# Interleaved half-width projection jobs on the tensor engine where new activations arrive, with the weight preparation order on the pool engine

A Trainium2 kernel in raw Bass, reviewed for correctness before it was run.

## The reference

~~~python
import math
import jax, jax.numpy as jnp
from jax import lax
import numpy as np
D_MODEL = 1024
BATCH = 1
SEQ = 1024
DEPTH = 2
HEAD_DIM = 64
Q_HEADS = 8
KV_HEADS = 2
GROUP = Q_HEADS // KV_HEADS
ATTN_WIDTH = Q_HEADS * HEAD_DIM
KV_WIDTH = KV_HEADS * HEAD_DIM
WINDOW = 128
BLOCK = 128
POOL_WIDTH = D_MODEL - ATTN_WIDTH
POOL_WINDOWS = (2, 4, 8, 16)
POOL_GROUPS = len(POOL_WINDOWS)
POOL_GC = POOL_WIDTH // POOL_GROUPS
EVEN_IN = ATTN_WIDTH + 2 * KV_WIDTH + ATTN_WIDTH + POOL_WIDTH + POOL_WIDTH
EVEN_MIX = ATTN_WIDTH + POOL_WIDTH
CONV_WIDTH = D_MODEL
CONV_K = 31
ODD_IN = 3 * CONV_WIDTH
EPS = 1e-6
NEG = -1e30
N_EVEN = (DEPTH + 1) // 2
N_ODD = DEPTH // 2
def rms_norm(x, g):
    xf = x.astype(jnp.float32)
    y = xf * lax.rsqrt(jnp.mean(xf * xf, axis=-1, keepdims=True) + EPS)
    return (y * g.astype(jnp.float32)).astype(x.dtype)
def alibi_slopes(n):
    return jnp.exp2(-8.0 * jnp.arange(1, n + 1, dtype=jnp.float32) / n)
def sliding_window_attention(q, k, v, sinks):
    B, S, _ = q.shape
    nb = S // BLOCK
    q = q.reshape(B, nb, BLOCK, KV_HEADS, GROUP, HEAD_DIM)
    k = k.reshape(B, nb, BLOCK, KV_HEADS, HEAD_DIM)
    v = v.reshape(B, nb, BLOCK, KV_HEADS, HEAD_DIM)
    kpad = jnp.zeros_like(k[:, :1])
    vpad = jnp.zeros_like(v[:, :1])
    kk = jnp.concatenate([jnp.concatenate([kpad, k[:, :-1]], axis=1), k], axis=2)
    vv = jnp.concatenate([jnp.concatenate([vpad, v[:, :-1]], axis=1), v], axis=2)
    scores = jnp.einsum('bnqkgd,bnskd->bnkgqs', q, kk).astype(jnp.float32) * (HEAD_DIM ** -0.5)
    qi = jnp.arange(BLOCK)[:, None] + BLOCK
    sj = jnp.arange(2 * BLOCK)[None, :]
    dist = qi - sj
    key_pos = jnp.arange(nb)[:, None, None] * BLOCK + sj[None] - BLOCK
    valid = (dist >= 0)[None] & (dist < WINDOW)[None] & (key_pos >= 0)
    slopes = alibi_slopes(Q_HEADS).reshape(KV_HEADS, GROUP)
    bias = -slopes[:, :, None, None] * dist.astype(jnp.float32)
    scores = jnp.where(valid[None, :, None, None], scores + bias, NEG)
    sink = sinks.astype(jnp.float32).reshape(KV_HEADS, GROUP)[None, None, :, :, None, None]
    mx = jnp.maximum(jnp.max(scores, axis=-1, keepdims=True), sink)
    p = jnp.exp(scores - mx)
    p = p / (jnp.sum(p, axis=-1, keepdims=True) + jnp.exp(sink - mx))
    out = jnp.einsum('bnkgqs,bnskd->bnqkgd', p.astype(vv.dtype), vv)
    return out.reshape(B, S, ATTN_WIDTH)
def multiscale_pool(u, pool_w, pool_scale):
    B, S, _ = u.shape
    uf = u.astype(jnp.float32).reshape(B, S, POOL_GROUPS, POOL_GC)
    cs = jnp.concatenate([jnp.zeros_like(uf[:, :1]), jnp.cumsum(uf, axis=1)], axis=1)
    t = jnp.arange(S)[:, None]
    win = jnp.array(POOL_WINDOWS, dtype=jnp.int32)[None, :]
    lo = jnp.maximum(t + 1 - win, 0)
    cnt = (t + 1 - lo).astype(jnp.float32)
    lower = cs[:, lo, jnp.arange(POOL_GROUPS)[None, :]]
    pooled = (cs[:, 1:] - lower) / cnt[None, :, :, None] - uf
    y = jnp.einsum('bsgc,gcd->bsgd', pooled, pool_w.astype(jnp.float32))
    y = y * pool_scale.astype(jnp.float32).reshape(POOL_GROUPS, POOL_GC)
    return y.reshape(B, S, POOL_WIDTH).astype(u.dtype)
def even_mixer(h, w_in, sinks, pool_w, pool_scale, w_out):
    proj = h @ w_in
    splits = np.cumsum([ATTN_WIDTH, KV_WIDTH, KV_WIDTH, ATTN_WIDTH, POOL_WIDTH]).tolist()
    q, k, v, ga, u, gb = jnp.split(proj, splits, axis=-1)
    ya = sliding_window_attention(q, k, v, sinks).astype(h.dtype) * jax.nn.silu(ga)
    yb = multiscale_pool(u, pool_w, pool_scale) * jax.nn.silu(gb)
    return jnp.concatenate([ya, yb], axis=-1) @ w_out
def odd_mixer(h, w_in, dw_w, dw_b, ln_g, ln_b, w_out):
    proj = h @ w_in
    a, b, gate = jnp.split(proj, [CONV_WIDTH, 2 * CONV_WIDTH], axis=-1)
    glu = a * jax.nn.sigmoid(b)
    conv = lax.conv_general_dilated(
        glu, dw_w.astype(glu.dtype), window_strides=(1,), padding=[(CONV_K - 1, 0)],
        dimension_numbers=('NWC', 'WIO', 'NWC'), feature_group_count=CONV_WIDTH)
    cf = conv.astype(jnp.float32) + dw_b.astype(jnp.float32)
    mu = jnp.mean(cf, axis=-1, keepdims=True)
    var = jnp.mean(jnp.square(cf - mu), axis=-1, keepdims=True)
    cn = (cf - mu) * lax.rsqrt(var + EPS) * ln_g.astype(jnp.float32) + ln_b.astype(jnp.float32)
    y = jax.nn.silu(cn).astype(h.dtype) * jax.nn.silu(gate)
    return y @ w_out
def first_inputs(seed: int = 0) -> dict:
    key = jax.random.key(seed)
    ks = jax.random.split(key, 16)
    f32 = jnp.float32
    nrm = lambda k, shape, s: jax.random.normal(k, shape, f32) * s
    return {
        'x': nrm(ks[0], (BATCH, SEQ, D_MODEL), 1.0),
        'pre_norm': 1.0 + nrm(ks[1], (DEPTH, D_MODEL), 0.05),
        'post_norm': 1.0 + nrm(ks[2], (DEPTH, D_MODEL), 0.05),
        'a_w_in': nrm(ks[3], (N_EVEN, D_MODEL, EVEN_IN), D_MODEL ** -0.5),
        'a_sinks': nrm(ks[4], (N_EVEN, Q_HEADS), 0.5),
        'b_pool_w': nrm(ks[5], (N_EVEN, POOL_GROUPS, POOL_GC, POOL_GC), POOL_GC ** -0.5),
        'b_pool_scale': 1.0 + nrm(ks[6], (N_EVEN, POOL_WIDTH), 0.1),
        'ab_w_out': nrm(ks[7], (N_EVEN, EVEN_MIX, D_MODEL), EVEN_MIX ** -0.5),
        'c_w_in': nrm(ks[8], (N_ODD, D_MODEL, ODD_IN), D_MODEL ** -0.5),
        'c_dw_w': nrm(ks[9], (N_ODD, CONV_K, 1, CONV_WIDTH), CONV_K ** -0.5),
        'c_dw_b': nrm(ks[10], (N_ODD, CONV_WIDTH), 0.02),
        'c_ln_g': 1.0 + nrm(ks[11], (N_ODD, CONV_WIDTH), 0.05),
        'c_ln_b': nrm(ks[12], (N_ODD, CONV_WIDTH), 0.02),
        'c_w_out': nrm(ks[13], (N_ODD, CONV_WIDTH, D_MODEL), CONV_WIDTH ** -0.5),
    }
def first_block(x, pre_norm, post_norm, a_w_in, a_sinks, b_pool_w, b_pool_scale, ab_w_out,
              c_w_in, c_dw_w, c_dw_b, c_ln_g, c_ln_b, c_w_out):
    for layer in range(DEPTH):
        h = rms_norm(x, pre_norm[layer])
        if layer % 2 == 0:
            i = layer // 2
            y = even_mixer(h, a_w_in[i], a_sinks[i], b_pool_w[i], b_pool_scale[i], ab_w_out[i])
        else:
            i = layer // 2
            y = odd_mixer(h, c_w_in[i], c_dw_w[i], c_dw_b[i], c_ln_g[i], c_ln_b[i], c_w_out[i])
        x = x + rms_norm(y, post_norm[layer])
    return x
DEPTH_2 = 1
N_META = 16
D_MIX = D_MODEL
D_ATTN = D_MIX // 2
N_ATTN_HEADS = D_ATTN // HEAD_DIM
D_CONV = D_MIX - D_ATTN
N_CONV_GROUPS = D_CONV // HEAD_DIM
CONV_WIDTH_2 = 3
D_FF = 4 * D_MODEL
Q_BLOCK = 128
EPS_2 = 1e-5
NEG_INF = -1e30
D_IN_PROJ = 3 * D_ATTN + N_ATTN_HEADS + 3 * D_CONV
def rms_norm_2(x, g):
    xf = x.astype(jnp.float32)
    y = xf * lax.rsqrt(jnp.mean(xf * xf, axis=-1, keepdims=True) + EPS_2)
    return (y * g.astype(jnp.float32)).astype(x.dtype)
def head_rms_norm(y, n_groups, g):
    b, l, c = y.shape
    yf = y.astype(jnp.float32).reshape(b, l, n_groups, c // n_groups)
    yf = yf * lax.rsqrt(jnp.mean(yf * yf, axis=-1, keepdims=True) + EPS_2)
    return (yf.reshape(b, l, c) * g.astype(jnp.float32)).astype(y.dtype)
def forgetting_attention(q, k, v, log_f):
    L = q.shape[1]
    cum = jnp.cumsum(log_f.astype(jnp.float32), axis=1).transpose(0, 2, 1)
    scale = HEAD_DIM ** -0.5
    n_blocks = (L - N_META) // Q_BLOCK
    bounds = [(0, N_META)] + [(N_META + i * Q_BLOCK, N_META + (i + 1) * Q_BLOCK)
                              for i in range(n_blocks)]
    outs = []
    for lo, hi in bounds:
        qb, kb, vb = q[:, lo:hi], k[:, :hi], v[:, :hi]
        s = jnp.einsum('bqhd,bkhd->bhqk', qb, kb,
                       preferred_element_type=jnp.float32) * scale
        decay = cum[:, :, lo:hi, None] - cum[:, :, None, :hi]
        causal = jnp.arange(hi)[None, :] <= jnp.arange(lo, hi)[:, None]
        s = jnp.where(causal, s + decay, NEG_INF)
        p = jax.nn.softmax(s, axis=-1)
        outs.append(jnp.einsum('bhqk,bkhd->bqhd', p.astype(vb.dtype), vb))
    return jnp.concatenate(outs, axis=1)
def causal_depthwise_conv(u, w):
    L = u.shape[1]
    up = jnp.pad(u, ((0, 0), (CONV_WIDTH_2 - 1, 0), (0, 0)))
    y = w[0] * up[:, 0:L]
    for kk in range(1, CONV_WIDTH_2):
        y = y + w[kk] * up[:, kk:kk + L]
    return y
def second_inputs(seed: int = 0) -> dict:
    key = jax.random.key(seed)
    ks = jax.random.split(key, 14)
    f32 = jnp.float32
    x = jax.random.normal(ks[0], (BATCH, SEQ, D_MODEL), f32)
    meta_tokens = jax.random.normal(ks[1], (N_META, D_MODEL), f32)
    norm_mix_g = 1.0 + 0.02 * jax.random.normal(ks[2], (DEPTH_2, D_MODEL), f32)
    w_in = jax.random.normal(ks[3], (DEPTH_2, D_MODEL, D_IN_PROJ), f32) * D_MODEL ** -0.5
    b_f = (jnp.linspace(1.0, 6.0, N_ATTN_HEADS, dtype=f32)[None, :]
           + 0.1 * jax.random.normal(ks[4], (DEPTH_2, N_ATTN_HEADS), f32))
    conv_w = jax.random.normal(ks[5], (DEPTH_2, CONV_WIDTH_2, D_CONV), f32) * CONV_WIDTH_2 ** -0.5
    out_norm_g = 1.0 + 0.02 * jax.random.normal(ks[6], (DEPTH_2, D_MIX), f32)
    w_out = jax.random.normal(ks[7], (DEPTH_2, D_MIX, D_MODEL), f32) * D_MIX ** -0.5
    norm_mlp_g = 1.0 + 0.02 * jax.random.normal(ks[8], (DEPTH_2, D_MODEL), f32)
    w_ff1 = jax.random.normal(ks[9], (DEPTH_2, D_MODEL, D_FF), f32) * D_MODEL ** -0.5
    w_ff2 = jax.random.normal(ks[10], (DEPTH_2, D_FF, D_MODEL), f32) * D_FF ** -0.5
    final_norm_g = 1.0 + 0.02 * jax.random.normal(ks[11], (D_MODEL,), f32)
    return {"x": x, "meta_tokens": meta_tokens, "norm_mix_g": norm_mix_g, "w_in": w_in,
            "b_f": b_f, "conv_w": conv_w, "out_norm_g": out_norm_g, "w_out": w_out,
            "norm_mlp_g": norm_mlp_g, "w_ff1": w_ff1, "w_ff2": w_ff2,
            "final_norm_g": final_norm_g}
def second_block(x, meta_tokens, norm_mix_g, w_in, b_f, conv_w, out_norm_g, w_out,
              norm_mlp_g, w_ff1, w_ff2, final_norm_g):
    B = x.shape[0]
    meta = jnp.broadcast_to(meta_tokens.astype(x.dtype)[None], (B, N_META, D_MODEL))
    h = jnp.concatenate([meta, x], axis=1)
    L = h.shape[1]
    split_at = [D_ATTN, 2 * D_ATTN, 3 * D_ATTN, 3 * D_ATTN + N_ATTN_HEADS,
                3 * D_ATTN + N_ATTN_HEADS + D_CONV, 3 * D_ATTN + N_ATTN_HEADS + 2 * D_CONV]
    for layer in range(DEPTH_2):
        xn = rms_norm_2(h, norm_mix_g[layer])
        proj = jnp.einsum('bld,de->ble', xn, w_in[layer])
        q, k, v, f_logit, b_gate, c_gate, u = jnp.split(proj, split_at, axis=-1)
        log_f = jax.nn.log_sigmoid(f_logit.astype(jnp.float32) + b_f[layer].astype(jnp.float32))
        hs = (B, L, N_ATTN_HEADS, HEAD_DIM)
        y_attn = forgetting_attention(q.reshape(hs), k.reshape(hs), v.reshape(hs), log_f)
        y_attn = y_attn.reshape(B, L, D_ATTN)
        y_conv = b_gate * causal_depthwise_conv(c_gate * u, conv_w[layer].astype(u.dtype))
        y = jnp.concatenate([head_rms_norm(y_attn, N_ATTN_HEADS, out_norm_g[layer, :D_ATTN]),
                             head_rms_norm(y_conv, N_CONV_GROUPS, out_norm_g[layer, D_ATTN:])],
                            axis=-1)
        h = h + jnp.einsum('ble,ed->bld', y, w_out[layer])
        hn = rms_norm_2(h, norm_mlp_g[layer])
        a = jnp.square(jax.nn.relu(jnp.einsum('bld,df->blf', hn, w_ff1[layer])))
        h = h + jnp.einsum('blf,fd->bld', a, w_ff2[layer])
    h = rms_norm_2(h, final_norm_g)
    return h[:, N_META:]
def setup_inputs(seed=0):
    out = dict(first_inputs(seed))
    for name, value in second_inputs(seed + 1).items():
        if name != "x":
            out[name + "_2"] = value
    return out
def reference(
    x, pre_norm, post_norm, a_w_in, a_sinks, b_pool_w, b_pool_scale, ab_w_out, c_w_in, c_dw_w,
    c_dw_b, c_ln_g, c_ln_b, c_w_out, meta_tokens_2, norm_mix_g_2, w_in_2, b_f_2, conv_w_2,
    out_norm_g_2, w_out_2, norm_mlp_g_2, w_ff1_2, w_ff2_2, final_norm_g_2,
):
    x = first_block(
        x, pre_norm, post_norm, a_w_in, a_sinks, b_pool_w, b_pool_scale, ab_w_out, c_w_in,
        c_dw_w, c_dw_b, c_ln_g, c_ln_b, c_w_out,
    )
    return second_block(
        x, meta_tokens_2, norm_mix_g_2, w_in_2, b_f_2, conv_w_2, out_norm_g_2, w_out_2,
        norm_mlp_g_2, w_ff1_2, w_ff2_2, final_norm_g_2,
    )
_drawn_inputs = setup_inputs
def setup_inputs(seed=0):
    import zlib
    import numpy as np
    out = dict(_drawn_inputs(seed))
    spreads = {}
    factors = {'a_sinks': 3.003,
     'c_ln_b': 3.596,
     'norm_mix_g_2': 3.249,
     'out_norm_g_2': 40.784,
     'norm_mlp_g_2': 12.432,
     'final_norm_g_2': 19.163}
    for name, (base, spread) in spreads.items():
        noise = np.random.default_rng([zlib.crc32(name.encode()), seed]).standard_normal(out[name].shape)
        drawn = base * np.exp(spread * noise) if base else spread * noise
        out[name] = __import__('jax').numpy.asarray(drawn.astype(out[name].dtype))
    for name, factor in factors.items():
        out[name] = (out[name] * factor).astype(out[name].dtype)
    return out
~~~

## The kernel before

This version passed the check below.

Parts that the change does not touch are left out, as marked.

~~~python
from contextlib import ExitStack
import concourse.bass as bass
from concourse import mybir
ALU = mybir.AluOpType
ACT = mybir.ActivationFunctionType
AX = mybir.AxisListType
F32 = mybir.dt.float32
F32R = mybir.dt.float32r
BF16 = mybir.dt.bfloat16
I32 = mybir.dt.int32
P = 128
S = 1024
D = 1024
KD = D // P
NB = S // P
HALF = 512
HD = 64
HEADS = 8
GROUP = 4
META = 16
L = META + S
LP = 9 * P
MA = (META + HALF) // 2
DF = 4 * D
TAPS = 31
NEG = -1e30
WINDOWS = (2, 4, 8, 16)
EPS_A, EPS_B = 1e-6, 1e-5
QK_SCALE = HD ** -0.5
# ... lines 30 to 35 left out
C_MLP = C_OUT2 + KD
FG = 4
NG = DF // (FG * P)
C_END = C_MLP + 2 * NG * FG
Q0, K0, V0, U0, GB0, GA0 = 0, 4, 5, 6, 10, 14
OUT0, IN1, OUT1, IN2 = "out0", "in1", "out1", "in2"
N_A, N_B, N_G = "a", "b", "gate"
CONV_GROUPS = ((0, 1, 2, 3, 6, 7), (0, 1, 2, 3, 6, 7))
TAP_GROUPS = ((4, 0), (4, 1))
ADD_GROUP = 5
GLU_ORDER = (4, 5, 0, 1, 2, 3, 6, 7)
TAP_BATCH = (0, 6, 11, 16, 21, 26, TAPS)
ORDER0 = [*range(GB0), *range(GA0, GA0 + 4), *range(GB0, GA0)]
WORDER = [C_IN0 + n for n in ORDER0]
# ... lines 50 to 55 left out
P_GATEA = len(WORDER)
WORDER += [C_IN1 + 3 * g + 2 for g in range(KD)]
P_IN1C = len(WORDER)
LAST_GLU = [(g, n) for g in GLU_ORDER[5:] for n in (1, 0)]
# ... lines 60 to 63 left out
P_GATEB = len(WORDER)
# ... lines 65 to 69 left out
P_KA = len(WORDER)
# ... lines 71 to 73 left out
P_REST = len(WORDER)
REST = [*range(C_IN2 + 8, C_IN2 + 17), *range(C_IN2 + 21, C_IN2 + 25)]
# ... lines 76 to 79 left out
P_MLP = len(WORDER)
# ... lines 81 to 83 left out
NP = NG * FG // 2
WORDER += [FF1[0], FF1[2]]
P_END = len(WORDER)
EARLY = ((0, 1), (1, 1), (0, 2), (1, 2))
PRODUCTS = list(EARLY) + [(n, q) for n in range(2) for q in (5, 6, 7, 4, 3)]
PRODUCTS += [(n, q) for n in range(2, NP) for q in (1, 5, 6, 7, 2, 4, 3)]
MADE = {product: i + 1 for i, product in enumerate(PRODUCTS)}
U2, U3, C22, R22, C11, R11, C21, R21, C12, R12 = range(10)
TAKEN = [(0, t) for t in (U2, U3, C22, R22, C11, R11, C21, R21)] + [(1, C11), (1, R11), (0, C12), (0, R12)]
TAKEN += [(1, t) for t in (U2, U3, C22, R22, C21, R21, C12, R12)]
TAKEN += [(n, t) for n in range(2, NP) for t in (U2, U3, C22, R22, R11, C21, R21, C12, R12)]
TOOK = {taken: i + 1 for i, taken in enumerate(TAKEN)}
SQUARED = [(0, R22), (0, R11), (0, R21), (1, R11), (0, R12)] + [(1, t) for t in (R22, R21, R12)]
SQUARED += [(n, t) for n in range(2, NP) for t in (R22, R11, R21, R12)]
QUARTER = {R11: 0, R12: 1, R21: 2, R22: 3}
SUMS = [(i, k) for k in range(4) for i in (1, 3, 2, 4)]
HIGHS = [o for k in range(4) for o in ((0, k), (1, k), (0, k + 4))] + [(i, part) for i in (3, 2, 4) for part in range(2)]
LOWS = list(HIGHS)
W_LOWS = [(2, 0), (2, 1), (1, 2), (1, 3)] + [o for n in range(2, NP) for o in ((1, n), (2, n)) if o not in ((1, 2), (1, 3))]
W_LOWS += [(0, i) for i in range(4 * NG * FG)]
ORDER = (1, 5, 6, 7, 2, 4, 3)
PAIRED = ((1, 5), (6, 7), (2, 4), (3,))
NC = NG * FG
TILES = [(0, r) for r in range(7)]
TILES += [(c // FG + (c % FG > 0), r) for c in range(1, NC) for r in ((6,), (0, 1), (2, 3), (4, 5))[c % FG]
          if c // FG + (c % FG > 0) < NG]
COPIES = [(0, 2), (1, 2)] + [(n, 1) for n in range(NP)]
JOBS = [(OUT0, k, 0) for k in range(KD)] + [(OUT0, k, 1) for k in range(KD)]
# ... lines 112 to 121 left out
JOB = {job: n for n, job in enumerate(JOBS)}
ADDS = [P_IN1A + n for n in range(10, 16)] + [P_IN1B + n for n in range(10)] + [P_GATEA + n for n in range(8)]
# ... lines 124 to 129 left out
USE = {C_IN0 + n: USE0 + i for i, n in enumerate(ORDER0)}
USE.update({c: USE0 + 18 + n for n, c in enumerate(REST)})
USE.update({C_OUT2 + n: USE0 + 18 + len(REST) + n for n in range(KD)})
USE_MLP = USE0 + 18 + len(REST) + KD
X_IN0, X_OUT0, X_IN1, X_OUT1, X_IN2, X_MLP = 0, (8, 16), (24, 32), (40, 56), (48, 64), 72
G_PRE0, G_POST0, G_PRE1, G_POST1, G_DWB, G_LNG, G_LNB, G_MIX, G_OUTN, G_MLP = range(10)
NGAIN = 10
NW = 3
N_PRE0, N_MLP = range(2)
H_POST0, H_PRE1, H_LN, H_POST1, H_MIX = range(5)
LA = LB = 264
SQ_BANK = {(0, H_POST0): 6, (0, H_PRE1): 6, (0, H_LN): 6, (0, H_POST1): 5, (0, H_MIX): 5,
           (1, H_POST0): 5, (1, H_PRE1): 6, (1, H_LN): 7, (1, H_POST1): 7, (1, H_MIX): 7}
ADD_BANK = {(0, H_POST0): 7, (1, H_POST0): 7, (0, H_POST1): 6, (1, H_POST1): 4}
SCALED_BANKS = {(0, H_PRE1): (6, 7), (1, H_PRE1): (6, 7), (0, H_MIX): (5, 6), (1, H_MIX): (6, 7)}
GATED_BANKS = ((5, 6), (6, 7))
# ... lines 146 to 158 left out
def build(nc, x, meta, weights, gains, taps, pool_w, pool_scale, conv_w, b_f, sinks, final_g, out):
    with ExitStack() as ctx:
# ... lines 161 to 171 left out
        X = fixed("X", [P, KD, S])
        o_xh = top[0]
        o_xl = o_xh + KD * L * 4
        XHM = fixed("XHM", [P, KD, L], F32R)
        XLM = fixed("XLM", [P, KD, L], F32R)
        XH, XL = XHM[:, :, META:], XLM[:, :, META:]
        o_wl = top[0]
        WRAW = fixed("WRAW", [P, NW, D])
        WL = at("WL", [P, NW, D], o_wl, F32R)
        WH = fixed("WH", [P, NW, D], F32R)
        o_rb = top[0] + 4 * META
        RBM = fixed("RBM", [P, L])
        RB = RBM[:, META:]
        IDENT = fixed("IDENT", [P, P])
        GROUPS = fixed("GROUPS", [P, P])
        IDENTB = fixed("IDENTB", [P, P], BF16)
        MASKB = fixed("MASKB", [P, P], BF16)
        COLSEL = fixed("COLSEL", [P, 15])
        o_rowsel = top[0]
        ROWSEL = fixed("ROWSEL", [8, 8, P])
        GAINS = fixed("GAINS", [P, NGAIN, KD])
        PSCALE = fixed("PSCALE", [P, 4])
        CONVW = fixed("CONVW", [P, 4, 3])
        BF = fixed("BF", [8, 1])
        SINKS = fixed("SINKS", [P, HEADS])
        EPS = fixed("EPS", [P, 2])
        o_dist = top[0]
        DIST = fixed("DIST", [P, 2 * P])
        INVC = fixed("INVC", [P, 16])
        o_rt = top[0]
        RT = fixed("RT", [8, P])
        RR = fixed("RR", [8, P])
        SMALL = fixed("SMALL", [P, 96])
        area = top[0]
        assert area + 75904 <= nc.sbuf_usable_end, (area, nc.sbuf_usable_end)
        XTOK = at("XTOK", [P, NB, D], area)
        SQ = at("SQ", [P, 2, S], area + 61440)
        SSUM = at("SSUM", [P, S], area + 61440 + 8192)
        P0 = at("P0", [P, 18, S], area)
        PW = at("PW", [P, 4, P], area + 73728)
        VT0 = at("VT0", [P, NB, P], o_x)
        BIAS = at("BIAS", [P, HEADS, 2 * P], o_x + 4096)
# ... lines 214 to 216 left out
        PAD = [at(f"PAD{n}", [P, 16 + S], o_x + 14336 + 4160 * n) for n in range(2)]
        XD0 = nc.dram_tensor("x_kept0", (P, KD, S), F32, kind="Internal").ap()
        G1 = at("G1", [P, KD, TAPS - 1 + S], area)
        YG = at("YG", [P, KD, S], area + 33728)
        SQH = at("SQH", [P, 2, 2, HALF], area + 66496)
        SSUMH = (RBM[:, 0:HALF], RBM[:, HALF:S])
        RTH = (RT, RR)
        TAPW = at("TAPW", [P, KD, TAPS], area + 74688)
        ONES = at("ONES", [P, P], o_dist)
        XMT = G1[0:META, 1, TAPS - 1:]
        K2 = at("K2", [P, 4, L], area + 16896)
        KL2 = at("KL2", [P, 4, L], area + 16896, F32R)
        CU = G1[:, 0:4, 0:L]
        Q2 = at("Q2", [P, 4, S], area + 33536)
        QL2 = at("QL2", [P, 4, S], area + 33536, F32R)
        VF = [at(f"VF{n}", [P, L], area + 49920 + 4160 * n) for n in range(2)]
        T2 = [at(f"T2_{n}", [P, L], area + 49920 + 4160 * n) for n in range(2)]
        CUMH = at("CUMH", [8, L], area + 58240, F32R)
        CUML = at("CUML", [8, L], area + 54080, F32R)
        KH2 = at("KH2", [P, L], o_x + 27648, F32R)
        QH2 = at("QH2", [P, S], area + 49920, F32R)
        MXH = at("MXH", [8, P], o_rt, F32R)
        MXL = at("MXL", [8, P], o_rt + 512, F32R)
        o_m = (area + 58240, o_xh + 25600)
        KE = [[at(f"KE{r}{e}", [P, LP], o_m[r] + 4608 * e, F32R) for e in range(2)] for r in range(2)]
        QE = [[at(f"QE{r}{e}", [P, S], o_m[r] + 9216 + 4096 * e, F32R) for e in range(2)] for r in range(2)]
        o_s = (o_xh, o_xh + 12800)
        KK = [at(f"KK{e}", [P, LP], o_s[e], F32R) for e in range(2)]
        QQ = [at(f"QQ{e}", [P, S], o_s[e] + 4608, F32R) for e in range(2)]
        QM = [at("QM0", [P, S], o_rb, F32R), at("QM1", [P, S], o_s[1] + 8704, F32R)]
        VX = at("VX", [P, NB + 1, 4, 3 * HD], o_x)
# ... lines 248 to 251 left out
        HN = at("HN", [P, P], o_dist + 512, F32R)
        HSCALE = at("HSCALE", [P, 2], o_dist + 1024)
        YH = at("YH", [P, 4, L], area + 16896, F32R)
        YL = at("YL", [P, 4, S], area + 33536, F32R)
        CVH = at("CVH", [P, 4, S], o_xh + 49152, F32R)
        CVL = at("CVL", [P, 4, TAPS - 1 + S], area, F32R)[:, :, 0:L]
        XD = nc.dram_tensor("x_kept", (P, KD, S), F32, kind="Internal").ap()
        CUMD = nc.dram_tensor("cum_rows", (HEADS, 2, L), F32, kind="Internal").ap()
        XSH = at("XSH", [P, 4, HALF], o_xh, F32R)
        XSL = at("XSL", [P, 4, HALF], o_xh + 8192, F32R)
        XKH = at("XKH", [P, 4, S], o_xh + 16384, F32R)
        XKL = at("XKL", [P, 4, S], o_xh + 32768, F32R)
        XR = at("XR", [P, KD, S], o_x, F32R)
# ... lines 265 to 268 left out
        TS = {1: T1[:], 2: X[:, 0:4, 0:HALF], 3: T3[:], 4: X[:, 4:8, 0:HALF]}
        TL = {1: T1L[:], 2: XR[:, 0:4, 0:HALF], 3: T3L[:], 4: XR[:, 4:8, 0:HALF]}
        TH = {i: at(f"TH{i}", [P, 4, HALF], o, F32R)[:]
              for i, o in ((1, area + 58112), (2, area + 8192), (3, area + 16384), (4, o_xh + 57344))}
        STAGE = at("STAGE", [P, 4, HALF], area + 24576)
# ... lines 274 to 276 left out
        WS = (WS0[:], X[:, 0:4, HALF:])
        WSL = (WSL0[:], XR[:, 0:4, HALF:])
        WSH = (WSH0[:], XR[:, 4:8, HALF:])
# ... lines 280 to 283 left out
        TOUT = {2: at("TOUT2", [P, HALF], o_xh + 51200), 3: at("TOUT3", [P, HALF], o_xh + 53248),
# ... lines 285 to 287 left out
        AD = nc.dram_tensor("inner", (NG, 7, P, 2, HALF), F32, kind="Internal").ap()
        HKEPT = nc.dram_tensor("h_kept", (P, KD, S), F32, kind="Internal").ap()
        o_op = (o_xh, o_xh + 8192, area + 49920, area + 58112, area + 8192, area + 16384, area + 66304, o_xh + 16384,
                o_xh + 24576, o_xh + 32768, o_xh + 40960, area)
        OPR = [at(f"OPR{n}", [P, 2, HALF], o) for n, o in enumerate(o_op)]
        OPL = [at(f"OPL{n}", [P, 2, HALF], o, F32R) for n, o in enumerate(o_op)]
        OPH = [at(f"OPH{n}", [P, 2, HALF], o + 4096, F32R) for n, o in enumerate(o_op)]
        o_v = (area + 32768, area + 40960)
        VS = [at(f"VS{e}", [P, 4, 2, P], o) for e, o in enumerate(o_v)]
        VSL = [at(f"VSL{e}", [P, 4, 2, P], o, F32R) for e, o in enumerate(o_v)]
        VSH = [at(f"VSH{e}", [P, 4, 2, P], o + 4096, F32R) for e, o in enumerate(o_v)]
        o_acc = ([o_x + 4096 * n for n in range(4)], [o_x + 14336 + 4096 * n for n in range(4)],
                 [o_x + 28672, area + 24576, area + 28672, o_xh + 63488], [o_xh + 49152 + 4096 * n for n in range(4)])
        ACC = [[at(f"ACC{j}_{n}", [P, (S, S, S, HALF)[n]], o) for n, o in enumerate(o_acc[j])] for j in range(FG)]
        HT = [at(f"HT{n}", [P, HALF], o_rb + 2048 * n) for n in range(2)]
        GFIN = at("GFIN", [P, D], o_xh + 24576)
        OT = at("OT", [P, 4, D], o_xh + 28672)
        OSQ = at("OSQ", [P, D], o_xh + 45056)
        PS = ctx.enter_context(nc.psum_tensor("PS", [P, 8 * HALF], F32))
# ... lines 307 to 316 left out
        def sem(name):
            return ctx.enter_context(nc.semaphore(name))
# ... lines 319 to 435 left out
        I_C, I_B, I_F, I_V, I_K, I_Q = 0, 8, 12, 13, 17, 21
        UNITS0 = 2 * NB
        PAIRS = HEADS // 2
        UNITS2 = (((0,), (1,), (2, 3, 4)), ((0,), (1,), (2,), (3,), (4,), (5,), (6, 7, 8)))
        PER_HEAD = sum(len(half) for half in UNITS2)
        NU = HEADS * PER_HEAD
# ... lines 442 to 454 left out
        MAXES = {}
# ... lines 456 to 458 left out
        TURNS = {2 * PER_HEAD * (c - 1) + n: 2 * c + e for c in range(1, PAIRS) for e, n in ((0, 16), (1, 25))}
        W_DONE = [(psum_full, USE0 + c + 1) for c in range(P_OUT0[0])]
# ... lines 461 to 471 left out
        V = (C1[0], C2, C1[1])
# ... lines 473 to 488 left out
        BANKS = ({1: 2, 2: 2, 5: 4, 3: 4, 6: 5, 7: 6, 4: 6}, {1: 3, 2: 3, 5: 1, 3: 1, 6: 7, 7: 0, 4: 0})
# ... lines 490 to 492 left out
        LOW_BANK = 6
# ... lines 494 to 518 left out
        T_OUT = len(SUMS)
        H_OUT = len(SUMS) + 4 * NP
        S_OUT = 4 * NP
        TAKES = len(TAKEN)
# ... lines 523 to 528 left out
        def rows(t, halves=slice(0, 4)):
            return t[:, halves, :].rearrange("p a b -> p (a b)")
        def tokens(h):
            return slice(h * HALF, (h + 1) * HALF)
        def conv_out(h):
            return slice(0, HALF) if h == 0 else slice(TAPS - 1 + HALF, TAPS - 1 + S)
        def taps_of(h):
            return [*range(1, TAPS), 0] if h == 0 else list(range(TAPS))
        def ring(job):
            return bank(JOB[job] % 4)
        def wait_full(eng, job):
            eng.wait_ge(half_full, JOB[job] + 1)
        def wait_freed(eng, job):
            n = JOB[job]
            eng.wait_ge(bank_free[n % 4], n // 4 + 1)
        def freed_by(ins, job):
            ins.then_inc(bank_free[JOB[job] % 4], 1)
        def diagonal(b, n):
            n += 6 * (b % 2)
# ... lines 548 to 561 left out
        def _(sp):
            for b in range(NB):
                sp.dma_start(XTOK[:, b, :], x[b * P:(b + 1) * P, :]).then_inc(x_in[b], 16)
            def load(p):
                u = p % NW
                if p >= NW:
                    sp.wait_ge(*W_DONE[p - NW])
                sp.dma_start(WRAW[:, u, :], weights[WORDER[p]]).then_inc(w_in[u], 16)
            def keep_x(k):
                if k == 0:
                    sp.wait_ge(x_split, X_IN2[1] + KD)
                sp.dma_start(XD[:, k, :], X[:, k, :]).then_inc(x_kept, 16)
            def keep_cum():
# ... lines 575 to 618 left out
            for p in range(1, P_IN2B + 6):
                load(p)
                if 6 <= p < 10:
                    sp.wait_ge(squared, KD)
                    sp.wait_ge(x_split, X_IN0 + KD)
                    sp.dma_start(XD0[:, 2 * p - 12:2 * p - 10, :], X[:, 2 * p - 12:2 * p - 10, :]).then_inc(x_kept, 16)
                k = p - P_OUT0[0] - 3
# ... lines 626 to 703 left out
            def load_h(m):
# ... lines 705 to 710 left out
                t = 0 if n in (0, 2) else 1
                sp.dma_start(HT[t][:], HKEPT[:, 2 * j + e, tokens(half)]).then_inc(x_in[t], 16)
            made(NP - 2, 2)
            load_v(0)
# ... lines 715 to 760 left out
        def _(pool):
# ... lines 762 to 791 left out
            def high(p):
                u = p % NW
                if p >= NW:
                    pool.wait_ge(*W_DONE[p - NW])
                g.dma_start(WH[:, u, :], weights[WORDER[p]]).then_inc(w_hi[u], 16)
            def low(p):
                u, n = p % NW, p // NW + 1
                pool.wait_ge(w_in[u], 16 * n)
                pool.wait_ge(w_hi[u], 16 * n)
                g.tensor_tensor(WL[:, u, :], WRAW[:, u, :], WH[:, u, :].bitcast(F32), ALU.subtract)\
                    .then_inc(w_ready, 1)
            inited = Signal(sem_init)
            def init(ins):
# ... lines 805 to 844 left out
            BUILT = {P_IN1A + 4: (0,), P_IN1A + 6: (1,), P_IN1A + 11: (2,), P_IN1A + 13: (3,), P_IN1A + 15: (4,),
# ... lines 846 to 849 left out
            def high_c1(n):
                made(n - 2, 2)
                g.dma_start(WH[:, C1[n % 2], :], weights[FF1[2 * n]]).then_inc(w_hi[C1[n % 2]], 16)
            def low_c1(n):
                u = C1[n % 2]
                pool.wait_ge(w_in[u], c1_count(n))
                pool.wait_ge(w_hi[u], c1_count(n))
                g.tensor_tensor(WL[:, u, :], WRAW[:, u, :], WH[:, u, :].bitcast(F32), ALU.subtract)\
                    .then_inc(w_ready, 1)
            def high_c2(n):
                made(n - 2, 4)
                g.dma_start(c2_high(n), weights[FF1[2 * n + 1]][:, HALF:]).then_inc(w_hi[c2_slot(n)], 16)
            def low_c2(n):
                pool.wait_ge(w_hi[c2_slot(n)], c2_count(n))
                g.tensor_tensor(c2_low(n), c2_raw(n)[:, HALF:], c2_high(n).bitcast(F32), ALU.subtract)\
                    .then_inc(w_ready, 1)
            def sums(n):
                t, c2 = WS[n % 2], c2_raw(n)
# ... lines 868 to 871 left out
                    pool.wait_ge(t_sum, SUMS.index((3, 3)) + 1)
                g.tensor_tensor(t[:, 0, :], c2[:, 0:HALF], c2[:, HALF:], ALU.add).then_inc(ff_sum, 1)
                pool.wait_ge(sa_in[n % 2], 16 * (n // 2 + 1))
                made(n - 2, 6)
                pool.wait_ge(ff_sum, 4 * n + 1)
                g.tensor_tensor(t[:, 1, :], t[:, 0, :], t[:, 2, :], ALU.subtract).then_inc(ff_sum, 1)
                pool.wait_ge(ff_sum, 4 * n + 2)
                g.tensor_tensor(t[:, 2, :], t[:, 2, :], c2[:, 0:HALF], ALU.subtract).then_inc(ff_sum, 1)
                pool.wait_ge(s4_in[n % 2], 16 * (n // 2 + 1))
                g.tensor_tensor(t[:, 3, :], t[:, 3, :], t[:, 1, :], ALU.subtract).then_inc(ff_sum, 1)
                pool.wait_ge(ff_sum, 4 * n + 4)
            def low_sums(n):
                for i in range(2):
                    pool.wait_ge(ws_hi, 4 * n + 2 * i + 2)
                    two = slice(2 * i, 2 * i + 2)
                    g.tensor_tensor(WSL[n % 2][:, two, :], WS[n % 2][:, two, :], WSH[n % 2][:, two, :].bitcast(F32),
                                    ALU.subtract).then_inc(ws_ready, 1)
            for p in range(P_END):
                high(p)
                if p >= 1:
                    low(p - 1)
                for n, q in enumerate(ADDS):
                    if q == p:
                        add_tap(n)
                for b in BUILT.get(p, ()):
                    diagonals(b)
                if p == P_REST + 5:
                    pool.wait_ge(x_kept, 16 * (4 + KD))
                    g.memset(VX[:, :, :, HD:2 * HD], 1.0).then_inc(ext_init, 1)
                    pool.wait_ge(ext_init, 1)
                    init(g.memset(HN[:].bitcast(F32), 1.0 / HD))
                    for n in range(2):
                        own = slice(HD * n, HD * (n + 1))
                        other = slice(HD * (1 - n), HD * (2 - n))
                        init(g.memset(HSCALE[own, n:n + 1], 1.0))
                        init(g.memset(HSCALE[other, n:n + 1], EPS_B ** 0.5))
                if p == P_REST + 9:
                    pool.wait_ge(cum_kept, 32)
# ... lines 910 to 943 left out
            def high_v(i):
                if i >= 3:
                    pool.wait_ge(ff_made, made2(i - 3, 4))
                g.dma_start(WH[:, V[i % 3], :], weights[FF2[i]]).then_inc(w_hi[V[i % 3]], 16)
            def sums_v(i):
                u, e = V[i % 3], i % 2
# ... lines 950 to 967 left out
                g.tensor_tensor(WL[:, u, 0:HALF], WRAW[:, u, 0:HALF], WH[:, u, 0:HALF].bitcast(F32),
                                ALU.subtract).then_inc(w_ready, 1)
                for h in range(2):
                    two = slice(2 * h, 2 * h + 2)
                    pool.wait_ge(ws_hi, 4 * NP + 2 * i + h + 1)
                    g.tensor_tensor(VSL[e][:, two], VS[e][:, two], VSH[e][:, two].bitcast(F32),
                                    ALU.subtract).then_inc(w_ready, 1)
                g.tensor_tensor(low[:, 1, :, 1, :], raw[:, 1, :, 1, :], high[:, 1, :, 1, :].bitcast(F32),
                                ALU.subtract).then_inc(w_ready, 1)
            made(NP - 2, 2)
            high_v(0)
# ... lines 979 to 996 left out
        def _(pe):
            full = Signal(psum_full)
            def transposes_in():
                pe.wait_ge(consts, 2)
                for b in range(NB):
# ... lines 1002 to 1006 left out
                    full.by(last)
            def three(dst, wh, wl, xh, xl, first, last, cols=None):
                for n, (w, v) in enumerate(((wh, xh), (wh, xl), (wl, xh))):
                    for a, b in cols or ((0, HALF), (HALF, S)):
                        m = nc.tensor.matmul(dst[:, a:b], w, v[:, a:b], start=first and n == 0,
                                             stop=last and n == 2)
                return m
            def chunk(p, x_ready, meta=False, hooks=None):
                c = WORDER[p]
                u, use = p % NW, USE[c]
                pe.wait_ge(w_ready, p + 1)
                first = p < P_OUT0[0]
                pe.wait_ge(evacuated, max(use - 2, USE0) if first else use - 1)
                for k in range(KD):
                    for hook in (hooks or {}).get(k, ()):
                        hook()
                    pe.wait_ge(x_split, x_ready + k + 1)
                    w = (WH[:, u, k * P:(k + 1) * P], WL[:, u, k * P:(k + 1) * P])
                    if meta:
# ... lines 1026 to 1029 left out
                    else:
                        m = three(slot0(p) if first else slot(use), *w, XH[:, k, :], XL[:, k, :], k == 0, k == KD - 1)
                m.then_inc(psum_full, 1)
            def half_job(p, job, x_ready=None, hooks=()):
                n, h = JOB[job], job[2]
                u = p % NW
                pe.wait_ge(w_ready, p + 1)
                if n >= 4:
                    wait_freed(pe, JOBS[n - 4])
                for k in range(KD):
                    for at_k, hook in hooks:
                        if at_k == k:
                            hook()
                    if x_ready is not None:
                        pe.wait_ge(x_split, x_ready + k + 1)
                    m = three(ring(job), WH[:, u, k * P:(k + 1) * P], WL[:, u, k * P:(k + 1) * P],
                              XH[:, k, tokens(h)], XL[:, k, tokens(h)], k == 0, k == KD - 1, ((0, HALF),))
                m.then_inc(half_full, 1)
            def front_job(p, job, before, x_ready=None, hooks=()):
                u = p % NW
                pe.wait_ge(w_ready, p + 1)
                wait_freed(pe, JOBS[JOB[job] - 4])
                if before is not None:
                    wait_freed(pe, before)
                parts = ((ring(job)[:, 0:LA], 0, LA), (beyond(job[1]), LA, LA + LB))
                for k in range(KD):
                    for at_k, hook in hooks:
                        if at_k == k:
                            hook()
                    if x_ready is not None:
                        pe.wait_ge(x_split, x_ready + k + 1)
                    for dst, a, b in parts:
                        m = three(dst, WH[:, u, k * P:(k + 1) * P], WL[:, u, k * P:(k + 1) * P],
                                  XHM[:, k, a:b], XLM[:, k, a:b], k == 0, k == KD - 1, ((0, b - a),))
                m.then_inc(half_full, 1)
            def key_job(p, job, before, hooks=()):
                u = p % NW
                pe.wait_ge(w_ready, p + 1)
                wait_freed(pe, JOBS[JOB[job] - 4])
                for dst, a, b in ((ring(job)[:, 0:LA], 0, LA), (beyond(job[1]), LA, LA + LB)):
                    if a == LA:
                        wait_freed(pe, before)
                    for k in range(KD):
# ... lines 1073 to 1075 left out
                        m = three(dst, WH[:, u, k * P:(k + 1) * P], WL[:, u, k * P:(k + 1) * P],
                                  XHM[:, k, a:b], XLM[:, k, a:b], k == 0, k == KD - 1, ((0, b - a),))
                m.then_inc(half_full, 1)
            def norm_sum(n, ssum=SSUM):
                pe.wait_ge(consts, 7)
# ... lines 1081 to 1103 left out
            def block0():
# ... lines 1105 to 1125 left out
                def gate_steps(n, ks):
                    p = 14 + n
                    u = p % NW
                    for k in ks:
                        if k == 0:
                            pe.wait_ge(w_ready, p + 1)
                            pe.wait_ge(evacuated, USE0 + p)
                        m = three(slot(1), WH[:, u, k * P:(k + 1) * P], WL[:, u, k * P:(k + 1) * P], XH[:, k, :], XL[:, k, :],
# ... lines 1134 to 1211 left out
            def run_taps(b):
                n, part = divmod(b, 6)
                c, h = TAP_GROUPS[n]
                if part == 0:
                    pe.wait_ge(x_split, (X_IN1[1], X_IN2[0])[h] + KD)
                    wait_freed(pe, (N_A, c, h))
                    if n >= 1:
# ... lines 1219 to 1247 left out
                    half_job(P_IN1A + i, ((N_B, N_A)[i % 2], GLU_ORDER[i // 2], 0), X_IN1[0] if i == 0 else None, hooks)
                    if i == 0:
                        half_wide(1, H_POST0)
                    if i == 4:
                        half_wide(1, H_PRE1)
                    if i >= 8 and i % 2 == 0:
                        run_taps((i - 8) // 2)
                for i in range(10):
                    half_job(P_IN1B + i, ((N_B, N_A)[i % 2], GLU_ORDER[i // 2], 1), X_IN1[1] if i == 0 else None)
                    if i in (0, 2):
                        run_taps(4 + i // 2)
                for k in range(KD):
                    half_job(P_GATEA + k, (N_G, k, 0))
                mean1(0, 0, KD)
                for i in range(6):
                    hooks = {3: ((4, lambda: half_sum(0, H_LN)),), 4: ((2, lambda: half_wide(0, H_LN)),)}.get(i, ())
                    half_job(P_IN1C + i, ((N_A, N_B)[LAST_GLU[i][1]], LAST_GLU[i][0], 1), None, hooks)
            def out1_in2():
                for k in range(KD):
                    half_job(P_OUT1A + k, (OUT1, k, 0), X_OUT1[0] if k == 0 else None)
                for k in range(KD):
                    hooks = {0: ((6, lambda: half_sum(0, H_POST1)),), 1: ((2, lambda: half_wide(0, H_POST1)),),
                             4: ((1, lambda: half_sum(0, H_MIX)),), 5: ((1, lambda: half_wide(0, H_MIX)),)}.get(k, ())
                    half_job(P_GATEB + k, (N_G, k, 1), None, hooks)
                for b in range(6, 12):
                    run_taps(b)
                pe.wait_ge(m_split, 1)
                pe.wait_ge(group_ready, 2)
                for c in range(8):
                    hooks = ((1, lambda: half_sum(1, H_LN)), (5, lambda: half_wide(1, H_LN))) if c == 7 else ()
                    front_job(P_IN2A + c, (IN2, c, 0), (IN2, c - 2, 0) if c >= 2 else None,
                              X_IN2[0] if c == 0 else None, hooks)
                    if c == 4:
                        mean1(1, 0, KD)
                for k in range(KD):
                    half_job(P_OUT1B + k, (OUT1, k, 1), X_OUT1[1] if k == 0 else None)
                for c in range(4):
                    hooks = {0: ((6, lambda: half_sum(1, H_POST1)),), 3: ((KD + 1, lambda: half_sum(1, H_MIX)),)}.get(c, ())
                    key_job(P_KA + c, (IN2, 17 + c, 0), (IN2, 16 + c if c else 6, 0), hooks)
                    if c == 0:
                        half_wide(1, H_POST1)
                half_wide(1, H_MIX)
                for i, c in enumerate((*range(8), *range(17, 21))):
                    half_job(P_IN2B + i, (IN2, c, 1), X_IN2[1] if i == 0 else None)
            def max_tile(h, i):
                r, e = (h // 2) % 2, h % 2
                q = QE[r][e][:, i * P:(i + 1) * P]
                hi = META + P * (i + 1)
                if i == 0:
                    pe.wait_ge(ext_in[r], 96 * (h // 4 + 1))
                    if h == 0:
                        pe.wait_ge(v2_taken, 12)
                behind = 2 if h < 2 else 1
                if NB * h + i >= behind:
                    pe.wait_ge(m2_part, NB * h + i + 1 - behind)
                if i == 0 and h >= 1:
                    pe.wait_ge(m2_lo, h)
                def masked(q, dst, a, b, hi):
                    m = nc.tensor.matmul(dst, q, KE[r][e][:, a:b], start=True, stop=True)
                    if b > hi - P:
                        x = max(a, hi - P)
                        m = nc.tensor.matmul(dst[:, x - a:b - a], IDENTB[:], MASKB[:, x - (hi - P):b - (hi - P)],
# ... lines 1310 to 1405 left out
            def out2(n, ks):
                p = P_OUT2 + n
                u, use = p % NW, USE[C_OUT2 + n]
                pe.wait_ge(w_ready, p + 1)
                pe.wait_ge(evacuated, use - 1)
                if n == 0:
# ... lines 1412 to 1426 left out
            def product(n, q):
                e = n % 2
                if q == 1:
                    if n < 2:
                        pe.wait_ge(w_ready, P_MLP + n + 1)
                        pe.wait_ge(evacuated, USE_MLP - 1)
                    else:
                        pe.wait_ge(w_ready, w_low(1, n))
                        took(n - 2, R11)
                    w, x = (WH[:, C1[e], 0:HALF], WL[:, C1[e], 0:HALF]), (XSH[:], XSL[:])
# ... lines 1437 to 1464 left out
                elif q == 4:
                    pe.wait_ge(w_ready, w_low(2, n))
                    took(n, U3)
                    w, x = (c2_high(n), c2_low(n)), (TH[4][:], TL[4][:])
# ... lines 1469 to 1474 left out
                for k in range(4):
                    if n == 0:
                        if q == 1:
                            pe.wait_ge(x_split, x_low(0, k))
                        elif q == 2:
                            pe.wait_ge(x_split, x_low(0, 4 + k))
                        elif q == 5:
                            pe.wait_ge(x_split, x_low(1, k))
                        elif q in (4, 6, 7):
                            pe.wait_ge(x_split, x_low({6: 2, 7: 3, 4: 4}[q], k // 2))
                    c = slice(k * P, (k + 1) * P)
                    for i, (a, b) in enumerate(((w[0], x[0]), (w[0], x[1]), (w[1], x[0]))):
# ... lines 1487 to 1499 left out
            def product_v(c, q):
                gr, e, u = c // FG, c % 2, V[c % 3]
                r = ORDER.index(q)
                pe.wait_ge(w_ready, w_low(0, 4 * c + {1: 0, 5: 1, 6: 1, 7: 2, 2: 2, 4: 3, 3: 3}[q]))
                if c % FG == 0:
                    pe.wait_ge(a_split, lows_done(TILES.index((gr, r))))
# ... lines 1506 to 1545 left out
            for n in range(4):
                for b in ((0, 1), (2, 3), (), ())[n]:
                    wait_freed(pe, JOBS[len(JOBS) - 4 + (b - len(JOBS)) % 4])
                chunk(P_REST + n, X_IN2[1])
            heads_conv(0)
# ... lines 1551 to 1583 left out
        def _(act):
# ... lines 1585 to 1590 left out
            def hi(k, src, gain):
                nc.scalar.activation(XH[:, k, :], src, ACT.Copy, scale=GAINS[:, gain, k:k + 1]).then_inc(x_hi, 1)
            def half_hi(h, k, src):
                nc.scalar.activation(XH[:, k, tokens(h)], src, ACT.Copy).then_inc(x_hi, 1)
            def half_square(h, e, k, src):
                if k == 0 and e > 0:
# ... lines 1597 to 1694 left out
            def sigmoid_b(h, i):
                job = (N_B, GLU_ORDER[i], h)
                wait_full(act, job)
                freed_by(nc.scalar.activation(G1[:, GLU_ORDER[i], TAPS - 1 + h * HALF:TAPS - 1 + (h + 1) * HALF], ring(job),
                                              ACT.Sigmoid), job)
            act.wait_ge(x_split, X_OUT0[1] + KD)
            for k in range(KD):
                half_out(0, OUT0, H_POST0, k)
# ... lines 1703 to 1757 left out
            def gated_hi(h, between=()):
                for k in range(KD + 1):
# ... lines 1760 to 1762 left out
                    if k < KD:
                        act.wait_ge(cn_ready[h], k + 1)
                        if k >= 2:
                            act.wait_ge(x_split, X_OUT1[h] + k - 1)
                        nc.scalar.activation(bank(GATED_BANKS[h][k % 2]), G1[:, k, conv_out(h)], ACT.Silu,
                                             bias=GAINS[:, G_LNB, k:k + 1]).then_inc(cn_silu[h], 1)
# ... lines 1769 to 1774 left out
            for i in range(5):
                sigmoid_b(1, i)
                tap_products(P_IN1B + 2 * i)
                if i == 2:
                    group_out(0)
            act.wait_ge(x_split, X_IN1[1] + KD)
            for g in range(KD):
                silu_gate(0, g)
# ... lines 1783 to 1882 left out
            def keys_hi(c):
# ... lines 1884 to 1887 left out
                else:
                    wait_freed(act, (IN2, 20, 1))
                nc.scalar.activation(KH2[:], K2[:, c, :], ACT.Copy).then_inc(kq_hi, 1)
            def queries_hi(c):
# ... lines 1892 to 1962 left out
            for i, k in enumerate(OUT2):
# ... lines 1964 to 1970 left out
                if k < 4:
                    act.wait_ge(x_split, x_low(0, k))
                    act.wait_ge(x_kept, 16 * (4 + KD + i + 1))
                    act.wait_ge(squared, KD * N_MLP + i + 1)
# ... lines 1975 to 1983 left out
            def weights_hi(n):
                if n == 1:
                    act.wait_ge(x_split, x_low(0, KD - 1))
                    act.wait_ge(x_kept, 16 * (4 + 2 * KD))
                for i in range(4):
# ... lines 1989 to 2076 left out
        def _(dve):
            def then(ins):
                dve.wait_ge(step.sem, step.by(ins))
            def lo(x_ready, k, src, gain):
                dve.wait_ge(x_hi, x_ready + k + 1)
                v.scalar_tensor_tensor(out=XL[:, k, :], in0=src, scalar=GAINS[:, gain, k:k + 1], in1=XH[:, k, :].bitcast(F32),
                                       op0=ALU.mult, op1=ALU.subtract).then_inc(x_split, 1)
            def half_lo(h, x_ready, k, src):
                dve.wait_ge(x_hi, x_ready[h] + k + 1)
                v.tensor_tensor(XL[:, k, tokens(h)], src, XH[:, k, tokens(h)].bitcast(F32),
                                ALU.subtract).then_inc(x_split, 1)
            def half_add(h, e, k):
                dve.wait_ge(h_squared[h], KD * e + k + 1)
# ... lines 2090 to 2229 left out
            def add_output(h, stage, e, gain, ks):
                if stage == OUT0:
                    dve.wait_ge(x_back, 16 * KD)
                for k in ks:
# ... lines 2234 to 2243 left out
                    if k >= 3:
                        half_add(h, e + 1, k - 2)
            def scaled_lo(h, e, x_ready, gain, ks):
                n = KD * (e == H_MIX)
                for k in ks:
# ... lines 2249 to 2251 left out
                    if k < KD:
                        if k >= 2:
                            dve.wait_ge(x_split, x_ready[h] + k - 1)
                        v.scalar_tensor_tensor(out=bank(SCALED_BANKS[h, e][k % 2]), in0=X[:, k, tokens(h)],
                                               scalar=GAINS[:, gain, k:k + 1], in1=bank(4 + h), op0=ALU.mult,
# ... lines 2257 to 2265 left out
            def conv(h, g, first=0, end=TAPS):
                acc = bank(7)
                for i in range(first, end):
                    j = taps_of(h)[i]
                    src, tap = G1[:, g, h * HALF + j:(h + 1) * HALF + j], TAPW[:, g, j:j + 1]
                    if i == 0:
                        wait_freed(dve, (N_A, g, h))
                        dve.wait_ge(x_split, X_IN1[1] + KD)
                        then(v.tensor_scalar(acc, src, tap, GAINS[:, G_DWB, g:g + 1], ALU.mult, ALU.add))
                    elif i < TAPS - 1:
# ... lines 2276 to 2291 left out
            def normed(h, between=None):
                dve.wait_ge(h_wide[h], H_LN + 1)
                dve.wait_ge(cf_mid[h], KD)
                for k in range(KD + 2):
# ... lines 2296 to 2299 left out
                    if 1 <= k <= KD:
                        dve.wait_ge(cn_silu[h], k)
                        wait_freed(dve, (N_G, k - 1, h))
                        y = bank(GATED_BANKS[h][(k - 1) % 2])
                        v.tensor_tensor(y, y, YG[:, k - 1, tokens(h)], ALU.mult).then_inc(y1_ready[h], 1)
                    if k >= 2:
                        dve.wait_ge(y1_ready[h], k - 1)
# ... lines 2307 to 2394 left out
            def front_product(c):
                job = (IN2, 2 * c + 1, 0)
                wait_full(dve, job)
                wait_freed(dve, (IN2, 2 * c, 0))
                v.tensor_tensor(CU[:, c, 0:LA], ring(job)[:, 0:LA], CU[:, c, 0:LA], ALU.mult)
                freed_by(v.tensor_tensor(CU[:, c, LA:LA + LB], beyond(2 * c + 1), CU[:, c, LA:LA + LB], ALU.mult), job)
# ... lines 2401 to 2406 left out
            half_inverse(1, H_LN)
            wait_freed(dve, (IN2, 6, 0))
            normed(1, lambda: front_product(3))
            for k in range(1, KD):
# ... lines 2411 to 2415 left out
            half_inverse(1, H_MIX)
            wait_freed(dve, (IN2, 20, 0))
            scaled_lo(1, H_MIX, X_IN2, G_MIX, range(KD + 1))
            def take_long(c, dst, add=None):
# ... lines 2420 to 2429 left out
            for c in range(4):
                job = (IN2, 2 * c + 1, 1)
                wait_full(dve, job)
                wait_freed(dve, (IN2, 2 * c, 1))
                freed_by(v.tensor_tensor(CU[:, c, LA + LB:L], ring(job), CU[:, c, LA + LB:L], ALU.mult), job)
            for c in range(4):
# ... lines 2436 to 2796 left out
def kernel(**inputs):
# ... lines 2798 to 2837 left out
    for name, t in arrays.items():
        arrays[name] = t = np.ascontiguousarray(t)
        args.append(nc.dram_tensor(name, t.shape, mybir.dt.from_np(t.dtype), kind="ExternalInput").ap())
    args.append(nc.dram_tensor("out", (S, D), F32, kind="ExternalOutput").ap())
# ... lines 2842 to 2845 left out
~~~

## The change

At three points the tensor engine starts a projection while its activation chunks are still being produced, so it idles between contraction steps. `half_jobs` interleaves two or three consecutive jobs with fixed lags, so each arriving chunk feeds several output chunks held in different PSUM banks. It is used for both halves of the odd layer's output projection and for the second half of the next input projection. Because three jobs together need all three weight slots ready, the pool engine prepares the low part of the third weight before fetching the next high part.

~~~diff
--- before.py
+++ after.py
@@ -886,10 +886,12 @@
                     two = slice(2 * i, 2 * i + 2)
                     g.tensor_tensor(WSL[n % 2][:, two, :], WS[n % 2][:, two, :], WSH[n % 2][:, two, :].bitcast(F32),
                                     ALU.subtract).then_inc(ws_ready, 1)
             for p in range(P_END):
+                if p == P_OUT1B + 3:
+                    low(p - 1)
                 high(p)
-                if p >= 1:
+                if p >= 1 and p != P_OUT1B + 3:
                     low(p - 1)
                 for n, q in enumerate(ADDS):
                     if q == p:
                         add_tap(n)
@@ -1044,8 +1046,23 @@
                         pe.wait_ge(x_split, x_ready + k + 1)
                     m = three(ring(job), WH[:, u, k * P:(k + 1) * P], WL[:, u, k * P:(k + 1) * P],
                               XH[:, k, tokens(h)], XL[:, k, tokens(h)], k == 0, k == KD - 1, ((0, HALF),))
                 m.then_inc(half_full, 1)
+            def half_jobs(p, jobs, lags, x_ready):
+                for t in range(KD + lags[-1]):
+                    for i, (job, lag) in enumerate(zip(jobs, lags)):
+                        k, u, h = t - lag, (p + i) % NW, job[2]
+                        if not 0 <= k < KD:
+                            continue
+                        if k == 0:
+                            pe.wait_ge(w_ready, p + i + 1)
+                            wait_freed(pe, JOBS[JOB[job] - 4])
+                        if i == 0:
+                            pe.wait_ge(x_split, x_ready + k + 1)
+                        m = three(ring(job), WH[:, u, k * P:(k + 1) * P], WL[:, u, k * P:(k + 1) * P],
+                                  XH[:, k, tokens(h)], XL[:, k, tokens(h)], k == 0, k == KD - 1, ((0, HALF),))
+                        if k == KD - 1:
+                            m.then_inc(half_full, 1)
             def front_job(p, job, before, x_ready=None, hooks=()):
                 u = p % NW
                 pe.wait_ge(w_ready, p + 1)
                 wait_freed(pe, JOBS[JOB[job] - 4])
@@ -1262,10 +1279,11 @@
                 for i in range(6):
                     hooks = {3: ((4, lambda: half_sum(0, H_LN)),), 4: ((2, lambda: half_wide(0, H_LN)),)}.get(i, ())
                     half_job(P_IN1C + i, ((N_A, N_B)[LAST_GLU[i][1]], LAST_GLU[i][0], 1), None, hooks)
             def out1_in2():
-                for k in range(KD):
-                    half_job(P_OUT1A + k, (OUT1, k, 0), X_OUT1[0] if k == 0 else None)
+                half_jobs(P_OUT1A, [(OUT1, k, 0) for k in range(2)], (0, 4), X_OUT1[0])
+                for k in range(2, KD):
+                    half_job(P_OUT1A + k, (OUT1, k, 0))
                 for k in range(KD):
                     hooks = {0: ((6, lambda: half_sum(0, H_POST1)),), 1: ((2, lambda: half_wide(0, H_POST1)),),
                              4: ((1, lambda: half_sum(0, H_MIX)),), 5: ((1, lambda: half_wide(0, H_MIX)),)}.get(k, ())
                     half_job(P_GATEB + k, (N_G, k, 1), None, hooks)
@@ -1278,18 +1296,21 @@
                     front_job(P_IN2A + c, (IN2, c, 0), (IN2, c - 2, 0) if c >= 2 else None,
                               X_IN2[0] if c == 0 else None, hooks)
                     if c == 4:
                         mean1(1, 0, KD)
-                for k in range(KD):
-                    half_job(P_OUT1B + k, (OUT1, k, 1), X_OUT1[1] if k == 0 else None)
+                half_jobs(P_OUT1B, [(OUT1, k, 1) for k in range(3)], (0, 1, 4), X_OUT1[1])
+                for k in range(3, KD):
+                    half_job(P_OUT1B + k, (OUT1, k, 1))
                 for c in range(4):
                     hooks = {0: ((6, lambda: half_sum(1, H_POST1)),), 3: ((KD + 1, lambda: half_sum(1, H_MIX)),)}.get(c, ())
                     key_job(P_KA + c, (IN2, 17 + c, 0), (IN2, 16 + c if c else 6, 0), hooks)
                     if c == 0:
                         half_wide(1, H_POST1)
                 half_wide(1, H_MIX)
+                half_jobs(P_IN2B, [(IN2, c, 1) for c in range(2)], (0, 1), X_IN2[1])
                 for i, c in enumerate((*range(8), *range(17, 21))):
-                    half_job(P_IN2B + i, (IN2, c, 1), X_IN2[1] if i == 0 else None)
+                    if i >= 2:
+                        half_job(P_IN2B + i, (IN2, c, 1))
             def max_tile(h, i):
                 r, e = (h // 2) % 2, h % 2
                 q = QE[r][e][:, i * P:(i + 1) * P]
                 hi = META + P * (i + 1)
~~~

## The check

The check is the build for the chip, then a run in the instruction-level simulator with its race detector on. The run must end, and the outputs must be finite and agree with the reference within bounds. The ways it can end:

A. it passes
B. a data race: two accesses to the same memory (SBUF, PSUM or DRAM) that nothing orders, a PSUM bank conflict among them
C. a semaphore race: a wait that different increments can meet, or an increment or clear that is not ordered with a wait and can change what the wait sees
D. deadlock or hang: instructions wait on each other for ever, whether the build finds the cycle, the simulator stops, or the run times out
E. NaN or inf turns up in an output or on the way
F. wrong values: finite, but they differ from the reference by more than the check allows
G. a read of memory that was never written or still holds another tile's data, or an access out of bounds
H. the build refuses the kernel: no space, an operand or instruction that the hardware rules do not allow, or a check of the builder such as low-precision accumulation
I. the chip stops the program with an error

## The review, before the run

**Weight slots (`NW = 3`), the main deadlock risk.**
- In `half_jobs(P_OUT1B, …, (0, 1, 4), …)` the third job waits at t=4 for `w_ready >= P_OUT1B + 3`, before job 0 has finished.
- In the old pool order, `low(P_OUT1B+2)` followed `high(P_OUT1B+3)`. That call waits on `W_DONE[P_OUT1B]`, the completion of job 0, which would close a cycle.
- The new branch runs `low(p - 1)` first at exactly `p == P_OUT1B + 3`, and the second condition stops it running twice. The lows keep their order, so every `w_ready` count still means the same weight.
- `load` and `high` of P_OUT1B+2 wait only on `W_DONE[P_OUT1B-1]`, the last front job, which is earlier in PE order.
- The two-job calls need `low(p+1)`. It follows `high(p+2)`, which waits on `W_DONE[p-1]`, also earlier in PE order. No reorder is needed there.

**Ring banks.** Consecutive `JOB` numbers give distinct banks modulo 4, so no two open accumulation groups share a bank. Each job waits for `JOBS[JOB[job] - 4]` at its own k=0.
- OUT1B: the waits are for IN2 chunks 4, 5 and 6. `front_job` c=6 and c=7 already waited for chunks 4 and 5 through `before`. DVE runs `wait_freed(dve, (IN2, 6, 0))` before `normed(1, …)`, whose output PE needs anyway.
- IN2B: the waits are for (IN2,17,0) and (IN2,18,0). `key_job` c=1 and c=2 already waited for both.
- OUT1A: job 1 waits for the fourth P_IN1C job. PE has not waited for it before. Its producer was issued earlier and should not need an OUT1 result.

**Activations.**
- Only i=0 waits on `x_split`, but it comes first at each t and covers k=t. A lagged job reads k=t-lag, which is already covered.
- For t ≥ 8 all eight chunks have been waited for.

**Completion counts.**
- Jobs finish at t=7, 8, 11 (OUT1B), t=7, 11 (OUT1A) and t=7, 8 (IN2B). `half_full` therefore rises in `JOB` order, one per job.
- `wait_full` and the weight-done waits keep their meaning.
- Every job still completes after all eight `x_split` waits. Consumers, and later writers of `XH`/`XL`, therefore keep the ordering they had.

**Earlier PSUM writes.** Jobs 1 and 2 now write their banks before all activations exist. The visible temporaries of that period (`GATED_BANKS`, `SCALED_BANKS`, `SQ_BANK`, `ADD_BANK`, `bank(4 + h)`, conv's `bank(7)`) are banks 4–7. The ring is 0–3 and guarded by `bank_free`.

**Weight overwrite.** `load` and `high` into a slot still wait for completion of the job that read it. `low(P_OUT1B+2)` running earlier touches another slot than `high(P_OUT1B+3)`.

**Indices and numerics.**
- `u = (p + i) % NW` matches the loader.
- The remaining loops start at 2, 3 and `i >= 2`, so no job is lost or repeated.
- Per bank, the products, their order and the start/stop flags are unchanged.

**Least trusted place: OUT1A and the pool's tap additions.**
- `low(P_OUT1A+1)` follows any `add_tap` scheduled at P_OUT1A+1. The rest of `ADDS` is not shown.
- If that addition needed a ScalarE product issued after ScalarE drains OUT1 job 0, PE would wait at t=4 for a weight behind an addition behind job 0. That would be a deadlock the old order did not have.
- The visible pattern argues against it. `tap_products(P_IN1B + 2 * i)` follows the sigmoid of that same job, while an addition at pool index p precedes `low(p)`. Its products must therefore serve later indices.
- The calls step by two and the additions start at the even index P_IN1A+10. That suggests a lead of at least two, so an addition at P_OUT1A+1 would depend on P_OUT1A-1 at the latest.

Chances: A 84%, B 3%, C 2%, D 8%, E 0.5%, F 1%, G 0.5%, H 0.5%, I 0.5%.

Forecast: A.

## The result

The version passed the check. It also gave the right result on a Trainium2 chip.

## Which parts matter

Each of these was run through the same check:

- the change without its part at lines 890 to 891 (from `high(p)`) of the kernel before: deadlocked ("DeadlockException: Deadlock detected! / simulate(): machine quiescent with 6 timeline(s) still parked — deadlock: /   core 0 I-14858: parked on SemWait { wait: SyncWait { sync_type: semaphore, id: 149, ant_name: Some("half_full"), wait_mode: sem_ge_imm, wait_value: Some(81), wait_reg: None }, receive_overhead_ns: 4 }")
- the change without its part at lines 1266 to 1267 (from `for k in range(KD):`) of the kernel before: passed the check

## Why

**Pool order against tensor engine order.** This is the place a run decides. In tensor engine order, the third job of `half_jobs(P_OUT1B, [(OUT1, k, 1) for k in range(3)], (0, 1, 4), X_OUT1[1])` executes `pe.wait_ge(w_ready, p + i + 1)` at t = 4. The first job's last matmul, which raises `half_full`, comes only at t = 7. The value `P_OUT1B + 3` is reached by `low(P_OUT1B + 2)`.

In the former pool order, `high(P_OUT1B + 3)` stands before `low(P_OUT1B + 2)`. It takes the slot of weight `P_OUT1B`, because `NW = 3`, so it first waits on `W_DONE[P_OUT1B]`, the end of the first job. The pool engine would then wait for the tensor engine to pass t = 7, while the tensor engine waits at t = 4 for a `low` that the pool engine has not reached.

The run without that part deadlocked, parked on `half_full` with `wait_value: Some(81)`. Counted in tensor engine order, 16 + 16 + 10 + 8 + 6 + 8 + 8 + 8 = 80 jobs precede the first second-half `OUT1` job. If `JOBS` follows that order, 81 is exactly that job's completion. The message does not name the engine of the parked instruction.

The passing version runs `low(p - 1)` before `high(p)` on that one trip, and `p != P_OUT1B + 3` keeps it from running twice. Dropping that second condition would have raised `w_ready` one too far from then on, so a later wait could pass before its weight was ready (not run).

**Two-job calls.** The second job needs `low(p + 1)`, which follows `high(p + 2)`. That waits on `W_DONE[p - 1]`, a job finished earlier in tensor engine order, so no reorder is needed. The version with both two-job calls passed. The run that restored the old `OUT1` first half also passed, so the rest does not depend on that part.

**Open accumulation groups.** By the same count, the interleaved jobs are 56 and 57, then 80 to 82, then 92 and 93. `ring(job)` uses `JOB[job] % 4`, giving banks 0–1, 0–2 and 0–1. The Trainium skill, page "PSUM — Partial Sum Buffer", states that a group's first matmul clears the written-bits of a whole bank in the quadrants it writes. Two open groups in one bank would therefore have spoiled each other's sums; distinct banks rule that out.

**Bank reuse.** Each job keeps `wait_freed(pe, JOBS[JOB[job] - 4])` at its k = 0. For job 82 that is (IN2, 6, 0). The vector engine runs `wait_freed(dve, (IN2, 6, 0))` before `normed(1, …)`, whose output the first job needs at t = 0.

**Activations.** Only `i == 0` waits on `x_split`. That suffices because its lag is 0 and it is handled first in each trip, so a chunk `t - lag` has already been waited for. A later lag smaller than the first would let that job read a chunk before it has been waited for (not run).

**Completion order.** `half_full` is one shared count, so increments must follow job order. Lags that never decrease give finishes at t = 7, 8, 11 for three jobs, and 7, 11 or 7, 8 for two. Decreasing lags would let a reader take another job's completion for its own (not run).

**Not settled.** The lines that define the remaining `ADDS`, `BUILT` and `W_DONE` entries are not printed. That their waits do not close another cycle rests on the pass. No run shows whether the interleaving saves time.

## On a chip

The stated run on a Trainium2 chip gave the right result, so correctness is not left open for the inputs tried there. Nothing shown gives times, so whether the tensor engine idles less on the chip remains open.

## The review in hindsight

The review was right, and the deciding step was its trace of the weight slots: "the third job waits at t=4 for `w_ready >= P_OUT1B + 3`, before job 0 has finished", set against `high(P_OUT1B+3)` waiting for job 0. The run without the pool part deadlocked on `half_full`, as that cycle predicts.

Its check that the two-job calls need no reorder, by naming the job that `high(p+2)` waits for, also agrees with the pass.

Its least trusted place, the tap additions around the first `OUT1` half, held. The support offered there, "a lead of at least two", was an inference from the visible pattern and was marked as such. The passing run closes that doubt for this order; the printed lines alone do not. No real flaw shows.

## What to carry to other kernels

When jobs that used to run one after another are interleaved, list every resource the later jobs now need before the first one ends, and check that no producer waits for the first job's end before supplying it. With as many jobs in flight as there are buffer slots, refilling the first slot must come after the preparation of the last slot in the producer's program order; here the old order deadlocked. Also check that open accumulation groups lie in different PSUM banks and that completions on a shared count still arrive in job order.
